# A change to a kernel

A Trainium2 kernel in raw Bass. Each change is traced through the code before it is run; then its result is given, and at the end why.

## The inputs

From the reference program:

~~~python
D_MODEL = 1024
BATCH = 1
SEQ = 1024
DEPTH = 2
GRID_W = 64
CTX_LEN = 256
Q_BLOCK = 128
ROPE_BASE = 10000.0
RMS_EPS = 1e-6
LN_EPS = 1e-5
MLA_HEADS = 8
MLA_Q_LORA = 384
MLA_KV_LORA = 256
MLA_NOPE = 64
MLA_ROPE = 32
MLA_V = 64
MLA_QK = MLA_NOPE + MLA_ROPE
MLA_SCALE = MLA_QK ** -0.5
HEAD_DIM = 64
GQA_HEADS = 8
GQA_KV_HEADS = 2
GQA_GROUP = GQA_HEADS // GQA_KV_HEADS
GQA_SCALE = HEAD_DIM ** -0.5
MIX_WIDTH = MLA_HEADS * MLA_V + GQA_HEADS * HEAD_DIM
IN_SPLITS = (MLA_Q_LORA,
             MLA_Q_LORA + MLA_KV_LORA,
             MLA_Q_LORA + MLA_KV_LORA + MLA_ROPE,
             MLA_Q_LORA + MLA_KV_LORA + MLA_ROPE + GQA_HEADS * HEAD_DIM,
             MLA_Q_LORA + MLA_KV_LORA + MLA_ROPE + (GQA_HEADS + GQA_KV_HEADS) * HEAD_DIM)
IN_COLS = MLA_Q_LORA + MLA_KV_LORA + MLA_ROPE + (GQA_HEADS + 2 * GQA_KV_HEADS) * HEAD_DIM
N_GROUPS = 4
EXPERTS_PER_GROUP = 8
N_EXPERTS = N_GROUPS * EXPERTS_PER_GROUP
TOP_K = 2
D_FF_EXPERT = 512
MOE_BLOCK = 128
def setup_inputs(seed: int = 0) -> dict:
    key = jax.random.key(seed)
    ks = jax.random.split(key, 26)
    f32 = jnp.float32
    L, D = DEPTH, D_MODEL
    def nrm(k, shape, scale):
        return jax.random.normal(k, shape, f32) * scale
    return {
        "x": nrm(ks[0], (BATCH, SEQ, D), 1.0),
        "c": nrm(ks[1], (BATCH, D), 1.0),
        "ctx": nrm(ks[2], (BATCH, CTX_LEN, D), 1.0),
        "c_ctx": nrm(ks[3], (D,), 1.0),
        "w_ada": nrm(ks[4], (L, D, 6 * D), D ** -0.5),
        "b_ada": nrm(ks[5], (L, 6 * D), 0.02),
        "w_in": nrm(ks[6], (L, D, IN_COLS), D ** -0.5),
        "g_q_a": 1.0 + nrm(ks[7], (L, MLA_Q_LORA), 0.02),
        "w_q_b": nrm(ks[8], (L, MLA_Q_LORA, MLA_HEADS * MLA_QK), MLA_Q_LORA ** -0.5),
        "g_kv_a": 1.0 + nrm(ks[9], (L, MLA_KV_LORA), 0.02),
        "w_kv_b": nrm(ks[10], (L, MLA_KV_LORA, MLA_HEADS * (MLA_NOPE + MLA_V)), MLA_KV_LORA ** -0.5),
        "g_gqa_q": 1.0 + nrm(ks[11], (L, HEAD_DIM), 0.02),
        "g_gqa_k": 1.0 + nrm(ks[12], (L, HEAD_DIM), 0.02),
        "w_o": nrm(ks[13], (L, MIX_WIDTH, D), MIX_WIDTH ** -0.5 * BETA),
        "ln1_g": 1.0 + nrm(ks[14], (L, D), 0.02),
        "ln1_b": nrm(ks[15], (L, D), 0.02),
        "w_router_grp": nrm(ks[16], (L, D, N_GROUPS), D ** -0.5),
        "b_router_grp": nrm(ks[17], (L, N_GROUPS), 0.01),
        "w_router_exp": nrm(ks[18], (L, D, N_EXPERTS), D ** -0.5),
        "b_router_exp": nrm(ks[19], (L, N_EXPERTS), 0.01),
        "w_gate": nrm(ks[20], (L, N_EXPERTS, D, D_FF_EXPERT), D ** -0.5),
        "w_up": nrm(ks[21], (L, N_EXPERTS, D, D_FF_EXPERT), D ** -0.5),
        "w_down": nrm(ks[22], (L, N_EXPERTS, D_FF_EXPERT, D), D_FF_EXPERT ** -0.5 * BETA),
        "ln2_g": 1.0 + nrm(ks[23], (L, D), 0.02),
        "ln2_b": nrm(ks[24], (L, D), 0.02),
    }
def setup_inputs(seed=0):
    import zlib
    import numpy as np
    out = dict(_drawn_inputs(seed))
    spreads = {}
    factors = {'ctx': 4.284,
     'g_q_a': 8.0,
     'g_kv_a': 8.0,
     'g_gqa_q': 8.0,
     'g_gqa_k': 8.0,
     'b_router_grp': 8.0,
     'b_router_exp': 6.266}
    for name, (base, spread) in spreads.items():
        noise = np.random.default_rng([zlib.crc32(name.encode()), seed]).standard_normal(out[name].shape)
        drawn = base * np.exp(spread * noise) if base else spread * noise
        out[name] = __import__('jax').numpy.asarray(drawn.astype(out[name].dtype))
    for name, factor in factors.items():
        out[name] = (out[name] * factor).astype(out[name].dtype)
    return out
~~~

## The kernel

This version passes the check below. Parts that the changes do not touch are left out, as marked.

~~~python
import numpy as np
import concourse.bass as bass
from concourse import mybir
from contextlib import ExitStack, contextmanager
F32 = mybir.dt.float32
I32 = mybir.dt.int32
F32R = mybir.dt.float32r
ALU = mybir.AluOpType
ACT = mybir.ActivationFunctionType
AX = mybir.AxisListType
P = 128
D = 1024
# ... lines 13 to 15 left out
KC = D // P
CT = CTX // P
LT = SEQ // P
NT = CT + LT
# ... lines 20 to 23 left out
H_MLA, QLORA, KVLORA, NOPE, ROPE, VD = 8, 384, 256, 64, 32, 64
QK = NOPE + ROPE
# ... lines 26 to 33 left out
Z_ALL = Z_V + H_KV * HD
NGRP, PER, NE, TOPK, FF = 4, 8, 32, 2, 512
# ... lines 36 to 43 left out
        self.eng, self.sem, self.base, self.n = eng, sem, 0, 0
    def start(self, base):
        self.base, self.n = base, 0
# ... lines 47 to 61 left out
def modulation(nc, A, S):
    NW, BUF = 512, 3
    with ExitStack() as cx:
# ... lines 65 to 81 left out
        def _(sp):
            for layer in range(DEPTH):
                w = A["w_ada"][layer].rearrange("(p a) n -> p a n", a=KC)
                with sp.Fori(0, per) as i:
                    for u in range(BUF):
                        if layer:
                            sp.wait_ge(mm_done, (i + layer * per - 1) * BUF + u + 1)
                            sp.dma_start(wt[:, u], w[:, :, bass.ds((i * BUF + u) * NW, NW)]).then_inc(w_full[u], 16)
                        else:
                            sp.wait_ge(mm_done, i * BUF)
                            sp.dma_start(wt[:, u], w[:, :, bass.ds((i * BUF + u) * NW, NW)]).then_inc(w_full[u], 16)
# ... lines 93 to 96 left out
        def _(act):
            act.dma_start(ccol[:, 0, :], A["c_ctx"].rearrange("(p a) -> p a", a=KC)).then_inc(small, 16)
            act.dma_start(ccol[:, 1, :], A["c"][0].rearrange("(p a) -> p a", a=KC)).then_inc(small, 16)
# ... lines 100 to 129 left out
def projections(nc, A, S, C, layer):
    last_layer = layer == DEPTH - 1
    ZW = Z_ALL // 3
    with ExitStack() as cx:
        new_semaphore = cx.enter_context(semaphores(nc))
        def sb(name, shape, dt=F32):
            return cx.enter_context(nc.sbuf_tensor(f"{name}{layer}", shape, dt))
        def sem(name):
            return new_semaphore(f"{name}{layer}")
        w_in = sb("w_in", [P, KC, Z_ALL])
# ... lines 140 to 146 left out
        hT = sb("hT", [P, KC, P])
# ... lines 148 to 152 left out
        qa = sb("qa", [P, 5, P])
        qaT = sb("qaT", [P, 5, P])
        q_tok = sb("q_tok", [P, H_MLA + 1, QK])
        k_tok = sb("k_tok", [P, H_MLA, QK])
# ... lines 157 to 171 left out
        zp = cx.enter_context(nc.psum_tensor(f"zp{layer}", [P, 3, 512], F32))
        up = cx.enter_context(nc.psum_tensor(f"up{layer}", [P, 3, 512], F32))
        w_loaded, x_loaded = sem("w_loaded"), sem("x_loaded")
# ... lines 175 to 183 left out
        PRE, A2, B1 = 8, 5, 16
# ... lines 185 to 187 left out
        def _(sp):
            def load_x(t):
                sp.dma_start(xt[:, :], S["x_s"].rearrange("(t p) n -> t p n", p=P)[bass.ds(t, 1)]
                             .rearrange("a p n -> p (a n)")).then_inc(x_loaded, 16)
            def store(t, ends=0):
                for b in range(2):
                    sp.wait_ge(freed[b], 1 + 6 * t + 6 - ends)
                for n in range(2):
                    sp.dma_start(S["q_mla"][bass.ds(t, 1), n].rearrange("a p h n -> p (a h) n"),
                                 qT[n][:, :, :].bitcast(F32)).then_inc(q_stored, 16)
                    sp.dma_start(S["k_mla"][n, :, :, bass.ds(t * P, P)], kT[n][:, :, :].bitcast(F32)).then_inc(q_stored, 16)
                sp.dma_start(S["q_gqa"][bass.ds(t, 1)].rearrange("a p h n -> p (a h) n"), gqT[:, :, :].bitcast(F32)).then_inc(q_stored, 16)
                sp.dma_start(S["k_gqa"][:, :, bass.ds(t * P, P)], gkT[:, :, :].bitcast(F32)).then_inc(q_stored, 16)
# ... lines 201 to 206 left out
            sp.dma_start(w_in[:, :, :], w).then_inc(w_loaded, 16)
            sp.dma_start(w_q[:, :, :], A["w_q_b"][layer].rearrange("(a p) n -> p a n", p=P)).then_inc(w_loaded, 16)
            sp.dma_start(w_kv[:, :, :], A["w_kv_b"][layer].rearrange("(a p) n -> p a n", p=P)).then_inc(w_loaded, 16)
# ... lines 210 to 219 left out
        def _(pool):
# ... lines 221 to 229 left out
            if layer == 0:
                nc.gpsimd.memset(C["zeros"][:, :], 0.0).then_inc(pool_step, 1)
                pool.wait_ge(pool_step, 1)
                pool.dma_start(S["xb"].rearrange("(b p) n -> p b n", p=P),
                               C["zeros"][:, :].unsqueeze(1).to_broadcast([P, NBP + 1, D])).then_inc(C["xb_zeroed"], 16)
            with pool.Fori(0, NT) as t:
# ... lines 236 to 243 left out
        def _(act):
            def part_a1(t, g):
                act.wait_ge(t_full, g + 1)
                act.wait_ge(z_full, 3 * t)
                for k in range(4):
                    ins = nc.scalar.activation(hT[:, k, :], tp[0][:, k, :], ACT.Identity,
                                               bias=modt[:, bass.ds(t, 1), 0, k:k + 1].rearrange("p a b -> p (a b)"),
                                               scale=modt[:, bass.ds(t, 1), 1, k:k + 1].rearrange("p a b -> p (a b)"))
                ins.then_inc(freed[0], 1)
            def part_a2(t):
                act.wait_ge(z_full, 3 * t + 1)
                nc.scalar.activation(z[:, 0:ZW], zp[:, 0, 0:ZW], ACT.Copy).then_inc(z_act, 1)
                act.wait_ge(z_act, t + 1)
                act.wait_ge(z_out, 2 * t + 1)
                nc.scalar.activation(junk[:, 0:QLORA], z[:, 0:QLORA], ACT.Square, scale=QLORA ** -0.5,
                                     accum_out=ms[:, 0:1]).then_inc(act_step, 1)
                act.wait_ge(act_step, 2 * t + 1)
                nc.scalar.activation(junk[:, 0:KVLORA], z[:, QLORA:Z_KR], ACT.Square, scale=KVLORA ** -0.5,
                                     accum_out=ms[:, 1:2]).then_inc(act_step, 1)
                act.wait_ge(norm_out, t + 1)
                nc.scalar.activation(qa[:, 0:3, :].rearrange("p a n -> p (a n)"), z[:, 0:QLORA], ACT.Copy,
                                     scale=rstd[:, 0:1])
                nc.scalar.activation(qa[:, 3:5, :].rearrange("p a n -> p (a n)"), z[:, QLORA:Z_KR], ACT.Copy,
                                     scale=rstd[:, 1:2]).then_inc(qa_ready, 1)
            def part_b1(t, g):
                act.wait_ge(t_full, g + 3)
                act.wait_ge(up_full, 4 * t)
                nc.scalar.activation(qaT[:, 0:3, :], tp[0][:, 0:3, :], ACT.Copy).then_inc(freed[0], 1)
                for n in range(2):
                    act.wait_ge(up_full, 4 * t + n + 1)
                    nc.scalar.activation(q_tok[:, 4 * n:4 * n + 4, :], up[:, n, 0:4 * QK].rearrange("p (h d) -> p h d", h=4),
                                         ACT.Copy, scale=MLA_SCALE).then_inc(up_act, 1)
                act.wait_ge(up_full, 4 * t + 3)
                kv = up[:, 2, :].rearrange("p (h d) -> p h d", h=4)
                nc.scalar.activation(k_tok[:, 0:4, 0:NOPE], kv[:, :, 0:NOPE], ACT.Copy)
                act.wait_ge(q_stored, 16 * NST * t)
                nc.scalar.activation(v[:, 0:4 * VD].rearrange("p (h d) -> p h d", h=4),
                                     kv[:, :, NOPE:NOPE + VD], ACT.Copy).then_inc(up_act, 1)
                act.wait_ge(dve_step, PRE + A2 + 6 + t * (A2 + B1))
                nc.scalar.activation(gq2[:, :, 0, :], g_tok[:, 0:H_GQA, :], ACT.Copy)
                nc.scalar.activation(gk2[:, 0, :, :, :], g_tok[:, H_GQA:G_ALL, :].unsqueeze(2).to_broadcast([P, H_KV, 2, HD]),
                                     ACT.Copy).then_inc(g_hi, 1)
            def part_b2(t, g):
                act.wait_ge(q_stored, 16 * NST * t)
                for n, dst in enumerate((kT, kT, qT, qT)):
                    act.wait_ge(t_full, g + 5 + n)
                    h0 = 4 * (n % 2)
                    nc.scalar.activation(dst[0][:, h0:h0 + 4, :], tp[n % 2][0:QK, :, :], ACT.Copy).then_inc(hi_done, 1)
                act.wait_ge(t_full, g + 9)
                nc.scalar.activation(gqT[:, 0:4, :], tp[0][:, :, :], ACT.Copy).then_inc(freed[0], 1)
                act.wait_ge(t_full, g + 11)
                nc.scalar.activation(gkT[:, 0:2, :], tp[0][:, 0:2, :], ACT.Copy).then_inc(freed[0], 1)
            act.wait_ge(prep, 128)
            nc.scalar.activation(modt[:, 0:CT], mod[:, 0:1].to_broadcast([P, CT, 2, KC]), ACT.Copy)
# ... lines 298 to 310 stand in the diff
        def _(dve):
            ch = Chain(dve, dve_step)
            def turn(dst, src, heads, half, table, tile):
                w = 4 * half
                cos = table[:, bass.ds(tile, 1), 0, :].to_broadcast([P, heads, w])
                sin = table[:, bass.ds(tile, 1), 1, :].to_broadcast([P, heads, w])
# ... lines 317 to 325 left out
            def part_a1(t, g):
                dve.wait_ge(t_full, g + 2)
                dve.wait_ge(z_full, 3 * t)
                for k in range(4, KC):
                    ins = nc.vector.tensor_scalar(hT[:, k, :], tp[1][:, k - 4, :],
                                                  modt[:, bass.ds(t, 1), 1, k:k + 1].rearrange("p a b -> p (a b)"),
                                                  modt[:, bass.ds(t, 1), 0, k:k + 1].rearrange("p a b -> p (a b)"),
                                                  ALU.mult, ALU.add)
                ins.then_inc(freed[1], 1)
            def part_b1(t, g):
# ... lines 336 to 340 left out
                r = q_tok[:, :, NOPE:QK]
# ... lines 342 to 344 left out
                nc.vector.tensor_copy(k_tok[:, 4:8, 0:NOPE], kv[:, :, 0:NOPE])
# ... lines 346 to 353 left out
                ch.link(nc.vector.tensor_copy(k_tok[:, :, NOPE:QK],
                                              q_tok[:, H_MLA:H_MLA + 1, NOPE:QK].to_broadcast([P, H_MLA, ROPE])))
            def part_a2(t):
                for n in (1, 2):
                    dve.wait_ge(z_full, 3 * t + n + 1)
                    nc.vector.tensor_copy(z[:, n * ZW:(n + 1) * ZW], zp[:, n, 0:ZW]).then_inc(z_out, 1)
                dve.wait_ge(z_out, 2 * t + 2)
                zg = z[:, Z_G:Z_V].rearrange("p (h d) -> p h d", d=HD)
                ch.link(nc.vector.scalar_tensor_tensor(sq[:, :, :], zg, 1.0 / HD, zg, ALU.mult, ALU.mult))
                nc.vector.tensor_reduce(ms[:, 2:2 + G_ALL], sq[:, :, :], AX.X, ALU.add).then_inc(norm_in, 1)
                ch.step(nc.vector.tensor_copy(vg[:, :], z[:, Z_V:Z_ALL]))
                ch.step(nc.vector.tensor_copy(q_tok[:, H_MLA, NOPE:QK], z[:, Z_KR:Z_G]))
                dve.wait_ge(norm_out, t + 1)
                ch.link(nc.vector.tensor_tensor(gn[:, :, :], zg,
                                                rstd[:, 2:2 + G_ALL].unsqueeze(2).to_broadcast([P, G_ALL, HD]), ALU.mult))
                ch.link(nc.vector.tensor_tensor(gn[:, :, :], gn[:, :, :], g_row[:, :, :], ALU.mult))
            def part_b2(t, g):
                dve.wait_ge(q_stored, 16 * NST * t)
                for n, dst in enumerate((kT, kT, qT, qT)):
                    h0 = 4 * (n % 2)
                    dve.wait_ge(hi_done, 4 * t + n + 1)
                    nc.vector.tensor_tensor(dst[1][:, h0:h0 + 4, :], tp[n % 2][0:QK, :, :],
# ... lines 376 to 386 left out
            dve.wait_ge(w_loaded, 48)
            dve.wait_ge(t_loaded, 32)
            for k in range(3):
                ch.step(nc.vector.tensor_scalar(w_q[:, k, :], w_q[:, k, :], g_col[:, k:k + 1], None, ALU.mult))
# ... lines 391 to 410 stand in the diff
        def _(pe):
            ident = C["ident"]
            def bank_free(b, n):
                pe.wait_ge(freed[b], n)
            def part_x(t, taken):
                pe.wait_ge(x_loaded, 16 * (t + 1))
                for b in range(2):
                    bank_free(b, taken)
# ... lines 419 to 446 stand in the diff
                for n in range(2):
                    if n == 0:
# ... lines 449 to 454 left out
                bank_free(1, taken + 1)
                for n, b in ((0, 2), (1, 0)):
                    if n == 1:
                        pe.wait_ge(up_act, 3 * t + 1)
                    for k in range(2):
# ... lines 460 to 486 stand in the diff
            part_heads(NT - 1, taken + 1)
def load_keys_values(nc, S, KV, sp):
# ... lines 489 to 495 left out
def attention(nc, S, C, KV, layer, tiles, kb, name):
# ... lines 497 to 500 left out
    assert GRP[-1][1] == kb
# ... lines 502 to 504 left out
    with ExitStack() as cx:
        new_semaphore = cx.enter_context(semaphores(nc))
        def sb(n, shape, dt=F32):
            return cx.enter_context(nc.sbuf_tensor(f"{n}_{name}{layer}", shape, dt))
        def sem(n):
            return new_semaphore(f"{n}_{name}{layer}")
        qm = [sb(f"qm{n}", [QK, 2, H_MLA, P], F32R) for n in range(2)]
# ... lines 512 to 518 left out
        ot = sb("ot", [P, 2, P])
# ... lines 520 to 533 left out
        def _(sp):
            def q_rows(t, n):
                return S["q_mla"][bass.ds(2 * t + first, 2), n].rearrange("a p h n -> p a h n")
            def body(t):
                if not isinstance(t, int):
                    sp.wait_ge(s_full, STEPS * (t - 1) + 2 * H_MLA)
                for n in range(2):
                    for a in range(2):
                        sp.dma_start(qm[n][:, a].bitcast(F32), S["q_mla"][bass.ds(2 * t + (first + a), 1), n]
                                     .rearrange("a p h n -> p (a h) n")).then_inc(qm_loaded, 16)
                if not isinstance(t, int):
                    sp.wait_ge(s_full, STEPS * t)
                for a in range(2):
                    sp.dma_start(qg[:, a].bitcast(F32), S["q_gqa"][bass.ds(2 * t + (first + a), 1)]
                                 .rearrange("a p h n -> p (a h) n")).then_inc(qg_loaded, 16)
                if isinstance(t, int) and KV["fresh"]:
                    load_keys_values(nc, S, KV, sp)
            body(0)
            if turns > 1:
                with sp.Fori(1, turns) as t:
# ... lines 554 to 634 left out
        def _(act):
# ... lines 636 to 641 left out
            def spread(t, unit):
                act.wait_ge(r_full, UNITS * t + unit + 1)
                act.wait_ge(o_out, UNITS * t + unit)
                nc.scalar.activation(rb[:, :], op[:, 1, :], ACT.Copy).then_inc(r_out, 1)
            with act.Fori(0, turns) as t:
                exponential(t, 0)
                for n in range(STEPS):
# ... lines 649 to 652 left out
                    if NG == 3:
# ... lines 654 to 657 left out
                        nc.scalar.activation(pt[:, unit % 2, lo:hi, hh, a * P:(a + 1) * P], tp[:, 0:hi - lo, :],
                                             ACT.Copy).then_inc(t_act, 1)
# ... lines 660 to 706 left out
        def _(pool):
            with pool.Fori(0, turns) as t:
                for unit in range(UNITS):
                    pool.wait_ge(o_out, UNITS * t + unit + 1)
                    for a in range(2):
                        pool.dma_start(S["o_s"][bass.ds(2 * t + (first + a), 1), :, unit, :].rearrange("a p n -> p (a n)"),
                                       ot[:, a, :]).then_inc(o_stored, 16)
# ... lines 714 to 728 left out
def mix_and_route(nc, A, S, C, LG, layer, stream):
# ... lines 730 to 733 left out
    with ExitStack() as cx:
        new_semaphore = cx.enter_context(semaphores(nc))
        def sb(n, shape):
            return cx.enter_context(nc.sbuf_tensor(f"mr_{n}_{name}", shape, F32))
        def sem(n):
            return new_semaphore(f"mr_{n}_{name}")
        w_o = sb("w_o", [P, KC, D])
        w_r = sb("w_r", [P, KC, NR])
        b_r = sb("b_r", [P, NR])
        bc = sb("bc", [P, 5, D])
        ot = sb("ot", [P, KC, P])
        xt = sb("xt", [P, D])
        oT = sb("oT", [P, KC, P])
# ... lines 747 to 749 left out
        hT = sb("hT", [P, KC, P])
# ... lines 751 to 755 left out
        tp = [cx.enter_context(nc.psum_tensor(f"mr_tp{b}_{name}", [P, 4, P], F32)) for b in range(2)]
        mp = cx.enter_context(nc.psum_tensor(f"mr_mp_{name}", [P, D], F32))
# ... lines 758 to 764 stand in the diff
        block = cx.enter_context(nc.Block())
        STEPS = 9
        def row(ap, t):
            return ap.rearrange("(t p) n -> t p n", p=P)[bass.ds(t + first, 1)].rearrange("a p n -> p (a n)")
        @block.sync
        def _(sp):
            def load(t):
                sp.dma_start(ot[:, :, :], S["o_s"][bass.ds(t + first, 1)].rearrange("a p c n -> p (a c) n")).then_inc(o_loaded, 16)
# ... lines 773 to 780 stand in the diff
            for n, part in enumerate((2, 3, 4)):
                c0 = layer * 6 * D + part * D
# ... lines 783 to 789 left out
            with pool.Fori(0, n_tiles) as t:
                pool_rstd(nc, pool, C, mv, veps, rstd, mv_ready, eps_done, rstd_ready, t)
        @block.scalar
        def _(act):
# ... lines 794 to 800 stand in the diff
            def load_x(t):
                act.dma_start(xt[:, :], row(S["x_s"], t)).then_inc(x_loaded, 16)
# ... lines 803 to 808 left out
            take_o(0)
            with act.Fori(1, n_tiles) as t:
                take_o(t)
# ... lines 812 to 819 left out
        def _(pe):
            def groups(src, t_taken):
                for b in range(2):
                    pe.wait_ge(t_act if b == 0 else t_dve, t_taken)
                    for k in range(4):
# ... lines 825 to 832 stand in the diff
                    for k in range(KC):
                        ins = nc.tensor.matmul(mp[:, n * 512:(n + 1) * 512], oT[:, k, :], w_o[:, k, n * 512:(n + 1) * 512],
                                               start=(k == 0), stop=(k == KC - 1))
                    ins.then_inc(mix_full, 1)
            def route(t, taken):
                pe.wait_ge(h_ready, t + 1)
                groups(h, taken)
                pe.wait_ge(t_act, taken + 1)
                pe.wait_ge(t_dve, taken + 1)
                for k in range(KC):
                    ins = nc.tensor.matmul(rp[:, 0:NR], hT[:, k, :], w_r[:, k, :], start=(k == 0), stop=(k == KC - 1))
                ins.then_inc(r_full, 1)
            pe.wait_ge(w_loaded, 16)
# ... lines 846 to 848 left out
            with pe.Fori(1, n_tiles) as t:
                mix(t)
                route(t - 1, t - 1)
            route(n_tiles - 1, n_tiles - 1)
# ... lines 853 to 862 stand in the diff
            def norm(t):
                ch.start(1 + STEPS * t)
                for n in range(2):
                    dve.wait_ge(mix_full, 2 * t + n + 1)
# ... lines 867 to 869 left out
                dve.wait_ge(x_loaded, 16 * (t + 1))
# ... lines 871 to 880 left out
                assert ch.n == STEPS - 1
                nc.vector.tensor_tensor(h[:, :], h[:, :], bc[:, 1, :], ALU.add).then_inc(h_ready, 1)
            def logits(t):
                dve.wait_ge(r_full, t + 1)
                ch.step(nc.vector.tensor_tensor(LG[:, bass.ds(t + first, 1), :].rearrange("p a n -> p (a n)"), rp[:, 0:NR],
# ... lines 886 to 895 stand in the diff
                norm(t)
            take_h(n_tiles - 1)
            ch.start(STEPS * n_tiles)
            logits(n_tiles - 1)
def routing(nc, S, C, R, layer):
    t0 = 0 if layer < DEPTH - 1 else CT
    nt = NT - t0
    nb = n_blocks(nt)
    MAXB = nt
    with ExitStack() as cx:
        new_semaphore = cx.enter_context(semaphores(nc))
        def sb(n, shape, dt=F32):
            return cx.enter_context(nc.sbuf_tensor(f"rt_{n}{layer}", shape, dt))
        def sem(n):
            return new_semaphore(f"rt_{n}{layer}")
        T = {k: sb(f"t_{k}", list(C["dram"][k].shape)) for k in ("rev", "edges", "block_no", "upto")}
# ... lines 912 to 921 left out
        oh = [sb(f"oh{k}", [P, nt, PER]) for k in range(TOPK)]
        sel = sb("sel", [P, nt, NGRP, PER])
        leg = sb("leg", [P, nt, PER])
        E = [sb(f"E{k}", [P, nt, NGRP, PER]) for k in range(TOPK)]
# ... lines 926 to 942 left out
        def _(sp):
            for k, tile in T.items():
                sp.dma_start(tile[(slice(None),) * len(tile.shape)], C["dram"][k]).then_inc(tables, 16)
# ... lines 946 to 963 left out
        def _(dve):
# ... lines 965 to 1014 left out
            for k in range(TOPK):
# ... lines 1016 to 1026 left out
        def _(pool):
            pool.wait_ge(h_loaded, 16)
            for k in range(TOPK):
                pool.wait_ge(idx_ready, k + 1)
                for t in range(nt):
                    pool.indirect_dma_start(S["xb"][:, :], bass.IndirectOffsetOnAxis(R["idx"][:, k, t:t + 1], 0),
                                            h[:, t, :], None, bounds_check=S["xb"].shape[0] - 1).then_inc(scattered, 16)
            pool.wait_ge(scattered, 16 * TOPK * nt)
def experts(nc, A, S, C, R, layer):
    nb = n_blocks(NT if layer < DEPTH - 1 else LT)
    turns = (nb + 1) // 2
    FC = FF // P
    with ExitStack() as cx:
        new_semaphore = cx.enter_context(semaphores(nc))
        def sb(n, shape):
            return cx.enter_context(nc.sbuf_tensor(f"ex_{n}{layer}", shape, F32))
        def sem(n):
            return new_semaphore(f"ex_{n}{layer}")
        wg = sb("wg", [P, 2, KC, FF])
        wu = sb("wu", [P, 2, KC, FF])
        wd = sb("wd", [P, 2, FC, D])
        xb = sb("xb", [P, 2, D])
        xT = sb("xT", [P, KC, P])
        sg = sb("sg", [P, FF])
        hm = sb("hm", [P, FF])
        hT = sb("hT", [P, FC, P])
# ... lines 1053 to 1055 left out
        gp = cx.enter_context(nc.psum_tensor(f"ex_gp{layer}", [P, FF], F32))
        vp = cx.enter_context(nc.psum_tensor(f"ex_vp{layer}", [P, FF], F32))
        yp = cx.enter_context(nc.psum_tensor(f"ex_yp{layer}", [P, D], F32))
# ... lines 1059 to 1065 stand in the diff
            return eng.value_load(R["blk"][0:1, 0:1], min_val=1, max_val=nb)
        @block.sync
        def _(sp):
            n = filled(sp)
            with sp.Fori(0, turns) as i:
                for u in range(2):
# ... lines 1072 to 1081 stand in the diff
        @block.gpsimd
        def _(pool):
            n = filled(pool)
            rows = S["xb"].rearrange("(b p) n -> b p n", p=P)
            pool.dma_start(xb[:, 0, :], rows[0]).then_inc(x_loaded[0], 16)
            with pool.Fori(0, turns) as i:
                for u in range(2):
                    b = 2 * i + u
                    with pool.If(b < n):
                        pool.wait_ge(x_turned, 2 * b)
                        pool.dma_start(xb[:, 1 - u, :], rows[bass.ds(b + 1, 1)].rearrange("a p n -> p (a n)")).then_inc(x_loaded[1 - u], 16)
                        pool.wait_ge(y_act, b + 1)
                        pool.wait_ge(y_dve, b + 1)
                        pool.dma_start(rows[bass.ds(b, 1)].rearrange("a p n -> p (a n)"), y[:, :]).then_inc(y_stored, 16)
            pool.wait_ge(y_stored, n * 16)
        @block.tensor
        def _(pe):
            def turn_x(u, loads, b):
                pe.wait_ge(x_loaded[u], 16 * loads)
                for k in range(2):
                    pe.wait_ge(xT_act if k == 0 else xT_dve, b)
                    for c in range(4):
                        ins = nc.tensor.transpose(tx[k][:, c, :], xb[:, u, bass.ts(4 * k + c, P)], C["ident"][:, :])
# ... lines 1105 to 1107 left out
            with pe.Fori(0, turns) as i:
                for u in range(2):
                    b = 2 * i + u
                    with pe.If(b < n):
# ... lines 1112 to 1115 left out
                        for k in range(KC):
                            ins = nc.tensor.matmul(gp[:, :], xT[:, k, :], wg[:, u, k, :], start=(k == 0), stop=(k == KC - 1))
# ... lines 1118 to 1120 left out
                        for k in range(KC):
                            ins = nc.tensor.matmul(vp[:, :], xT[:, k, :], wu[:, u, k, :], start=(k == 0), stop=(k == KC - 1))
# ... lines 1123 to 1125 left out
                        pe.wait_ge(hT_ready, b)
                        for c in range(FC):
                            ins = nc.tensor.transpose(th[:, c, :], hm[:, bass.ts(c, P)], C["ident"][:, :])
                        ins.then_inc(h_turned, 1)
                        pe.wait_ge(hT_ready, b + 1)
                        pe.wait_ge(d_loaded[u], 16 * (i + 1))
                        pe.wait_ge(y_act, b)
                        pe.wait_ge(y_dve, b)
                        for m in range(2):
# ... lines 1135 to 1141 stand in the diff
                act.wait_ge(x_turned, 2 * b + 1)
                nc.scalar.activation(xT[:, 0:4, :], tx[0][:, :, :], ACT.Copy).then_inc(xT_act, 1)
            n = filled(act)
            take_x(0)
            with act.Fori(0, turns) as i:
                for u in range(2):
                    b = 2 * i + u
                    with act.If(b < n):
                        act.wait_ge(g_full, b + 1)
# ... lines 1151 to 1157 stand in the diff
        def _(dve):
            def take_x(b):
                dve.wait_ge(x_turned, 2 * b + 2)
# ... lines 1161 to 1163 left out
            with dve.Fori(0, turns) as i:
                for u in range(2):
                    b = 2 * i + u
                    with dve.If(b < n):
                        dve.wait_ge(u_full, b + 1)
                        dve.wait_ge(silu_done, b + 1)
                        dve.wait_ge(h_turned, b)
                        nc.vector.tensor_tensor(hm[:, :], sg[:, :], vp[:, :], ALU.mult).then_inc(hm_ready, 1)
# ... lines 1172 to 1178 stand in the diff
    last = layer == DEPTH - 1
    t0 = CT if last else 0
    nt = NT - t0
    with ExitStack() as cx:
        new_semaphore = cx.enter_context(semaphores(nc))
        def sb(n, shape):
            return cx.enter_context(nc.sbuf_tensor(f"cb_{n}{layer}", shape, F32))
        def sem(n):
            return new_semaphore(f"cb_{n}{layer}")
        y = [sb(f"y{k}", [P, nt, D]) for k in range(TOPK)]
# ... lines 1189 to 1192 left out
        stats = sb("stats", [P, 2, 6])
        mv = sb("mv", [P, 2])
# ... lines 1195 to 1201 stand in the diff
        STEPS = 7
        @block.gpsimd
        def _(pool):
            for t in range(nt):
# ... lines 1206 to 1213 stand in the diff
            c0 = layer * 6 * D + 5 * D
            sp.dma_start(bc[:, 0, :], S["ada"][0, c0:c0 + D].partition_broadcast(P)).then_inc(w_loaded, 16)
            sp.dma_start(bc[:, 1, :], S["ada"][1, c0:c0 + D].partition_broadcast(P)).then_inc(w_loaded, 16)
            sp.dma_start(bc[:, 2, :], A["ln2_g"][layer].partition_broadcast(P)).then_inc(w_loaded, 16)
            sp.dma_start(bc[:, 3, :], A["ln2_b"][layer].partition_broadcast(P)).then_inc(w_loaded, 16)
            xs = S["x_s"].rearrange("(t p) n -> t p n", p=P)
            dst = (out[0] if last else S["x_s"]).rearrange("(t p) n -> t p n", p=P)
            with sp.Fori(0, nt) as t:
                sp.wait_ge(x_used, t)
                sp.dma_start(xt[:, :], xs[bass.ds(t + t0, 1)].rearrange("a p n -> p (a n)")).then_inc(x_loaded, 16)
                sp.wait_ge(x2_ready, t + 1)
                sp.dma_start(dst[bass.ds(t, 1)].rearrange("a p n -> p (a n)"), x2[:, :]).then_inc(out_stored, 16)
            sp.wait_ge(out_stored, 16 * nt)
        @block.vector
# ... lines 1228 to 1240 stand in the diff
                    ya, yc = (y[k][:, bass.ds(t, 1), :].rearrange("p a n -> p (a n)") for k in range(TOPK))
                    ch.link(nc.vector.tensor_scalar(u[:, :], ya, w[0], None, ALU.mult))
                    ch.link(nc.vector.scalar_tensor_tensor(u[:, :], yc, w[1], u[:, :], ALU.mult, ALU.add))
                    ch.link(nc.vector.tensor_tensor(u[:, :], u[:, :], bc[:, gate, :], ALU.mult))
                    dve.wait_ge(x_loaded, 16 * (t + 1))
# ... lines 1246 to 1254 left out
                    assert ch.n == STEPS
CONSTS = ("ident", "tri", "ones", "mhalf", "eps")
def backbone(nc, A, consts, out, stop=None):
    S = {}
    def dram(name, shape):
        S[name] = nc.dram_tensor(name, shape, F32, kind="Internal").ap()
    dram("x_s", [NT * P, D])
    dram("h_s", [NT * P, D])
    dram("o_s", [NT, P, KC, P])
    dram("ada", [2, DEPTH * 6 * D])
    dram("q_mla", [NT, 2, QK, H_MLA, P])
    dram("q_gqa", [NT, P, H_GQA, P])
    dram("k_mla", [2, QK, H_MLA, NT * P])
    dram("k_gqa", [P, 2 * H_KV, NT * P])
    dram("v_s", [NT * P, (H_MLA + H_KV) * VD])
    dram("xb", [(NBP + 1) * P, D])
    with ExitStack() as cx:
        C = {k: cx.enter_context(nc.sbuf_tensor(f"c_{k}", list(consts[k].shape), F32)) for k in CONSTS}
        C["dram"] = consts
        C["xb_zeroed"] = cx.enter_context(nc.semaphore("xb_zeroed"))
        R = {"lg": cx.enter_context(nc.sbuf_tensor("logits", [P, NT, NGRP + NE], F32)),
             "wt": cx.enter_context(nc.sbuf_tensor("weights", [P, TOPK, NT], F32)),
             "idx": cx.enter_context(nc.sbuf_tensor("slots", [P, TOPK, NT], I32)),
             "blk": cx.enter_context(nc.sbuf_tensor("blocks", [P, NB + 3], I32))}
        loaded = cx.enter_context(nc.semaphore("consts_loaded"))
        with nc.Block() as block:
            @block.sync
            def _(sp):
                for k in CONSTS:
                    n = len(consts[k].shape)
# ... lines 1285 to 1290 left out
        for layer in range(DEPTH):
# ... lines 1292 to 1296 left out
            with ExitStack() as kx:
                new_semaphore = kx.enter_context(semaphores(nc))
                KV = {"k_mla": [kx.enter_context(nc.sbuf_tensor(f"k_mla{n}_{layer}", [QK, H_MLA, NT * P], F32R)) for n in range(2)],
                      "k_gqa": kx.enter_context(nc.sbuf_tensor(f"k_gqa{layer}", [P, 2 * H_KV, NT * P], F32R)),
                      "v": kx.enter_context(nc.sbuf_tensor(f"v_all{layer}", [P, NT, (H_MLA + H_KV) * VD], F32)),
# ... lines 1302 to 1370 left out
~~~

## The check

Each version is built for the chip and then run in the instruction-level simulator with its race detector on. The run must end, and the outputs must be finite and agree with the reference within bounds. A version can fail by a data race, a semaphore race, a deadlock, NaN or inf, wrong values, a read of memory that it has not written, or a refusal by the build. The simulator fills memory that was never written with NaN and refuses most reads of bytes that still belong to an earlier tile.

## Change 1, to the kernel above

~~~diff
--- before.py
+++ after.py
@@ -298,13 +298,13 @@
             nc.scalar.activation(modt[:, CT:NT], mod[:, 1:2].to_broadcast([P, LT, 2, KC]), ACT.Copy).then_inc(modt_ready, 1)
             act.wait_ge(dve_step, PRE)
             part_a1(0, 0)
-            part_a2(0)
             with act.Fori(1, NT) as t:
                 g = 2 + TG * (t - 1)
                 part_a1(t, g)
+                part_a2(t - 1)
                 part_b1(t - 1, g)
-                part_a2(t)
                 part_b2(t - 1, g)
+            part_a2(NT - 1)
             part_b1(NT - 1, 2 + TG * (NT - 1) - 2)
             part_b2(NT - 1, 2 + TG * (NT - 1) - 2)
         @block.vector
@@ -391,20 +391,18 @@
             for k in range(2):
                 ch.step(nc.vector.tensor_scalar(w_kv[:, k, :], w_kv[:, k, :], g_col[:, 3 + k:4 + k], None, ALU.mult))
             assert ch.n == PRE
-            ch.start(PRE)
             part_a1(0, 0)
-            part_a2(0)
-            assert ch.n == A2
             with dve.Fori(1, NT) as t:
                 g = 2 + TG * (t - 1)
-                ch.start((t - 1) * (A2 + B1) + (PRE + A2))
+                ch.start((t - 1) * (A2 + B1) + PRE)
                 part_a1(t, g)
+                part_a2(t - 1)
+                assert ch.n == A2
                 part_b1(t - 1, g)
-                assert ch.n == B1
-                part_a2(t)
                 assert ch.n == A2 + B1
                 part_b2(t - 1, g)
-            ch.start(PRE + A2 + (NT - 1) * (A2 + B1))
+            ch.start(PRE + (NT - 1) * (A2 + B1))
+            part_a2(NT - 1)
             part_b1(NT - 1, 2 + TG * (NT - 1) - 2)
             part_b2(NT - 1, 2 + TG * (NT - 1) - 2)
         @block.tensor
@@ -419,28 +417,32 @@
                     for k in range(4):
                         ins = nc.tensor.transpose(tp[b][:, k, :], xt[:, bass.ts(4 * b + k, P)], ident[:, :])
                     ins.then_inc(t_full, 1)
-            def groups(t, jobs, taken):
+            def groups(jobs, taken, between=None):
                 for n, job in enumerate(jobs):
                     b = n % 2
                     bank_free(b, taken + n // 2)
                     for k, (src, rows) in enumerate(job):
                         ins = nc.tensor.transpose(tp[b][0:rows, k, :], src, ident[:, :])
                     ins.then_inc(t_full, 1)
-            def part_z(t, taken):
-                bank_free(0, taken + 1)
-                bank_free(1, taken + 1)
-                for n in range(3):
+                    if between:
+                        between(n)
+            def part_z(t, n, taken=None, chunks=range(KC)):
+                if taken is not None:
+                    bank_free(0, taken + 1)
+                    bank_free(1, taken + 1)
+                if 0 in chunks:
                     if n == 0:
                         pe.wait_ge(z_act, t)
                     else:
                         pe.wait_ge(z_out, 2 * t)
-                    for k in range(KC):
-                        ins = nc.tensor.matmul(zp[:, n, 0:ZW], hT[:, k, :], w_in[:, k, n * ZW:(n + 1) * ZW],
-                                               start=(k == 0), stop=(k == KC - 1))
+                for k in chunks:
+                    ins = nc.tensor.matmul(zp[:, n, 0:ZW], hT[:, k, :], w_in[:, k, n * ZW:(n + 1) * ZW],
+                                           start=(k == 0), stop=(k == KC - 1))
+                if KC - 1 in chunks:
                     ins.then_inc(z_full, 1)
             def part_b1(t, taken):
                 pe.wait_ge(qa_ready, t + 1)
-                groups(t, [[(qa[:, k, :], P) for k in range(3)], [(qa[:, k, :], P) for k in (3, 4)]], taken)
+                groups([[(qa[:, k, :], P) for k in range(3)], [(qa[:, k, :], P) for k in (3, 4)]], taken)
             def part_up(t, taken):
                 bank_free(0, taken + 1)
                 HW = 4 * QK
@@ -460,27 +462,29 @@
                         ins = nc.tensor.matmul(up[:, b, :], qaT[:, 3 + k, :], w_kv[:, k, n * 512:(n + 1) * 512],
                                                start=(k == 0), stop=(k == 1))
                     ins.then_inc(up_full, 1)
-            def part_heads(t, taken):
+            def part_heads(t, taken, between=None):
                 pe.wait_ge(dve_step, PRE + A2 + B1 + t * (A2 + B1))
                 pe.wait_ge(up_act, 3 * t + 3)
                 pe.wait_ge(up_dve, t + 1)
                 gg = gq2[:, :, :, :].bitcast(F32).rearrange("p h a d -> p (h a d)")
                 kk = gk2[:, :, :, :, :].bitcast(F32).rearrange("p a h b d -> p (a h b d)")
-                groups(t, [[(k_tok[:, h, :], QK) for h in range(4)], [(k_tok[:, h, :], QK) for h in range(4, 8)],
+                groups([[(k_tok[:, h, :], QK) for h in range(4)], [(k_tok[:, h, :], QK) for h in range(4, 8)],
                            [(q_tok[:, h, :], QK) for h in range(4)], [(q_tok[:, h, :], QK) for h in range(4, 8)],
                            [(gg[:, bass.ts(j, P)], P) for j in range(4)], [(gg[:, bass.ts(j, P)], P) for j in range(4, 8)],
-                           [(kk[:, bass.ts(j, P)], P) for j in range(2)], [(kk[:, bass.ts(j, P)], P) for j in range(2, 4)]], taken)
+                           [(kk[:, bass.ts(j, P)], P) for j in range(2)], [(kk[:, bass.ts(j, P)], P) for j in range(2, 4)]], taken, between)
             pe.wait_ge(dve_step, PRE)
             pe.wait_ge(w_loaded, 48)
             part_x(0, 0)
-            part_z(0, 0)
+            for n in range(3):
+                part_z(0, n, 0 if n == 0 else None)
             with pe.Fori(1, NT) as t:
                 taken = 1 + 6 * (t - 1)
                 part_x(t, taken)
+                part_z(t, 0, taken)
                 part_b1(t - 1, taken + 1)
                 part_up(t - 1, taken + 1)
-                part_z(t, taken)
-                part_heads(t - 1, taken + 2)
+                part_z(t, 1)
+                part_heads(t - 1, taken + 2, lambda k: part_z(t, 2, chunks=[k]))
             taken = 1 + 6 * (NT - 1)
             part_b1(NT - 1, taken)
             part_up(NT - 1, taken)
@@ -758,7 +762,7 @@
         rp = cx.enter_context(nc.psum_tensor(f"mr_rp_{name}", [P, 512], F32))
         w_loaded, v_loaded, o_loaded, x_loaded = sem("w_loaded"), sem("v_loaded"), sem("o_loaded"), sem("x_loaded")
         t_full, t_act, t_dve = sem("t_full"), sem("t_act"), sem("t_dve")
-        o_taken = [sem("o_taken_act"), sem("o_taken_dve")]
+        o_taken = sem("o_taken")
         mix_full, r_full, steps = sem("mix_full"), sem("r_full"), sem("steps")
         mv_ready, eps_done, rstd_ready = sem("mv_ready"), sem("eps_done"), sem("rstd_ready")
         x1_ready, h_ready, out_stored = sem("x1_ready"), sem("h_ready"), sem("out_stored")
@@ -773,8 +777,7 @@
             load(0)
             sp.dma_start(w_o[:, :, :], A["w_o"][layer].rearrange("(a p) n -> p a n", p=P)).then_inc(w_loaded, 16)
             with sp.Fori(1, n_tiles) as t:
-                for e in o_taken:
-                    sp.wait_ge(e, t)
+                sp.wait_ge(o_taken, t)
                 load(t)
         @block.gpsimd
         def _(pool):
@@ -794,7 +797,7 @@
             def take_o(t):
                 act.wait_ge(o_loaded, 16 * (t + 1))
                 act.wait_ge(mix_full, 2 * t)
-                nc.scalar.activation(oT[:, 0:4, :], ot[:, 0:4, :], ACT.Copy).then_inc(o_taken[0], 1)
+                nc.scalar.activation(oT[:, :, :], ot[:, :, :], ACT.Copy).then_inc(o_taken, 1)
             def take_h(t):
                 act.wait_ge(t_full, 2 * t + 1)
                 nc.scalar.activation(hT[:, 0:4, :], tp[0][:, :, :], ACT.Copy).then_inc(t_act, 1)
@@ -825,8 +828,7 @@
                         ins = nc.tensor.transpose(tp[b][:, k, :], src[:, bass.ts(4 * b + k, P)], C["ident"][:, :])
                     ins.then_inc(t_full, 1)
             def mix(t):
-                for e in o_taken:
-                    pe.wait_ge(e, t + 1)
+                pe.wait_ge(o_taken, t + 1)
                 if not isinstance(t, int):
                     pe.wait_ge(steps, STEPS * (t - 1) + 3)
                 for n in range(2):
@@ -853,10 +855,6 @@
         @block.vector
         def _(dve):
             ch = Chain(dve, steps)
-            def take_o(t):
-                dve.wait_ge(o_loaded, 16 * (t + 1))
-                dve.wait_ge(mix_full, 2 * t)
-                nc.vector.tensor_copy(oT[:, 4:8, :], ot[:, 4:8, :]).then_inc(o_taken[1], 1)
             def take_h(t):
                 dve.wait_ge(t_full, 2 * t + 2)
                 nc.vector.tensor_copy(hT[:, 4:8, :], tp[1][:, :, :]).then_inc(t_dve, 1)
@@ -886,10 +884,8 @@
                                                 b_r[:, :], ALU.add))
             dve.wait_ge(v_loaded, 144)
             ch.link(nc.vector.tensor_scalar(bc[:, 2, :], bc[:, 2, :], 1.0, None, ALU.add))
-            take_o(0)
             norm(0)
             with dve.Fori(1, n_tiles) as t:
-                take_o(t)
                 take_h(t - 1)
                 ch.start(STEPS * t)
                 logits(t - 1)
@@ -1059,7 +1055,7 @@
         g_loaded, u_loaded, d_loaded, x_loaded = ([sem(f"{n}_loaded{u}") for u in range(2)] for n in "gudx")
         x_turned, xT_act, xT_dve = sem("x_turned"), sem("xT_act"), sem("xT_dve")
         g_full, u_full, silu_done, hm_ready = sem("g_full"), sem("u_full"), sem("silu_done"), sem("hm_ready")
-        h_turned, hT_ready, y_full = sem("h_turned"), sem("hT_ready"), sem("y_full")
+        h_turned, hT_ready, y_full = sem("h_turned"), sem("hT_ready"), [sem("y_full0"), sem("y_full1")]
         y_act, y_dve, y_stored = sem("y_act"), sem("y_dve"), sem("y_stored")
         block = cx.enter_context(nc.Block())
         def filled(eng):
@@ -1072,10 +1068,8 @@
                     b = 2 * i + u
                     with sp.If(b < n):
                         e = sp.value_load(R["blk"][0:1, bass.ds(b + 1, 1)], min_val=0, max_val=NE - 1)
-                        sp.wait_ge(y_full, 2 * i)
                         w = [A[k][layer][bass.ds(e, 1)].rearrange("e (a p) n -> p (e a) n", p=P) for k in ("w_gate", "w_up", "w_down")]
-                        if u:
-                            sp.wait_ge(y_full, 2 * i)
+                        sp.wait_ge(y_full[u], i)
                         sp.dma_start(wg[:, u], w[0]).then_inc(g_loaded[u], 16)
                         sp.dma_start(wu[:, u], w[1]).then_inc(u_loaded[u], 16)
                         sp.dma_start(wd[:, u], w[2]).then_inc(d_loaded[u], 16)
@@ -1135,7 +1129,7 @@
                             for c in range(FC):
                                 ins = nc.tensor.matmul(yp[:, m * 512:(m + 1) * 512], hT[:, c, :], wd[:, u, c, m * 512:(m + 1) * 512],
                                                        start=(c == 0), stop=(c == FC - 1))
-                        ins.then_inc(y_full, 1)
+                        ins.then_inc(y_full[u], 1)
         @block.scalar
         def _(act):
             def take_x(b):
@@ -1151,7 +1145,7 @@
                         act.wait_ge(hm_ready, b)
                         nc.scalar.activation(sg[:, :], gp[:, :], ACT.Silu).then_inc(silu_done, 1)
                         take_x(b + 1)
-                        act.wait_ge(y_full, b + 1)
+                        act.wait_ge(y_full[u], i + 1)
                         act.wait_ge(y_stored, 16 * b)
                         nc.scalar.activation(y[:, 0:512], yp[:, 0:512], ACT.Copy).then_inc(y_act, 1)
         @block.vector
@@ -1172,7 +1166,7 @@
                         take_x(b + 1)
                         dve.wait_ge(h_turned, b + 1)
                         nc.vector.tensor_copy(hT[:, :, :], th[:, :, :]).then_inc(hT_ready, 1)
-                        dve.wait_ge(y_full, b + 1)
+                        dve.wait_ge(y_full[u], i + 1)
                         dve.wait_ge(y_stored, 16 * b)
                         nc.vector.tensor_copy(y[:, 512:D], yp[:, 512:D]).then_inc(y_dve, 1)
 def combine(nc, A, S, C, R, layer, out):
@@ -1195,7 +1189,7 @@
         veps = sb("veps", [P, 1])
         rstd = sb("rstd", [P, 1])
         filler = sb("filler", [P, 1])
-        gathered, w_loaded, x_loaded = sem("gathered"), sem("w_loaded"), sem("x_loaded")
+        gathered, w_loaded, x_loaded = [sem(f"gathered{t}") for t in range(nt)], sem("w_loaded"), sem("x_loaded")
         steps, mv_ready, eps_done, rstd_ready = sem("steps"), sem("mv_ready"), sem("eps_done"), sem("rstd_ready")
         x_used, x2_ready, out_stored = sem("x_used"), sem("x2_ready"), sem("out_stored")
         block = cx.enter_context(nc.Block())
@@ -1206,8 +1200,8 @@
                 for k in range(TOPK):
                     pool.indirect_dma_start(y[k][:, t, :], None, S["xb"][:, :],
                                             bass.IndirectOffsetOnAxis(R["idx"][:, k, t:t + 1], 0),
-                                            bounds_check=S["xb"].shape[0] - 1).then_inc(gathered, 16)
-            with pool.Fori(0, nt) as t:
+                                            bounds_check=S["xb"].shape[0] - 1).then_inc(gathered[t], 16)
+            for t in range(nt):
                 pool_rstd(nc, pool, C, mv, veps, rstd, mv_ready, eps_done, rstd_ready, t)
         @block.sync
         def _(sp):
@@ -1228,13 +1222,13 @@
         def _(dve):
             ch = Chain(dve, steps)
             dve.wait_ge(w_loaded, 64)
-            dve.wait_ge(gathered, 16 * TOPK * nt)
             for gate, first, n in ((0, 0, CT), (1, CT, LT)):
                 if last and gate == 0:
                     continue
                 done = 0 if last else first
-                with dve.Fori(0, n) as i:
+                for i in range(n):
                     t = i + done
+                    dve.wait_ge(gathered[t], 16 * TOPK)
                     ch.start((i + done) * STEPS)
                     dve.wait_ge(x2_ready, t)
                     w = [R["wt"][:, k, bass.ds(t, 1)] for k in range(TOPK)]
~~~

### Trace

1. Hunks in diff order.
 - projections ACT: `part_a2(t-1)` now follows `part_a1(t)` and precedes `part_b1(t-1)`; touches z, ms, qa, z_act, act_step, qa_ready.
 - projections DVE: same move; Chain bases; z, vg, q_tok, gn, dve_step, z_out.
 - projections PE: `part_z` split by column block and chunk; block 0 sits before `part_b1(t-1)`, block 1 after `part_up`, block 2 chunk by chunk inside `part_heads`; zp banks 0 to 2, z_full.
 - mix_and_route: oT copied whole by ACT; one `o_taken`.
 - experts: `y_full` becomes two semaphores; the SP weight wait is per slot.
 - combine: `gathered` becomes nt semaphores; DVE and Pool loops unrolled.

2. dve_step counts. `part_a2` has sq link, vg step, q_tok step and two gn links: 5 = A2. Old increments ran A2(0), B1(0), A2(1), B1(1); the new order gives the same sequence. At t=1 the base is 8, after a2 13, after b1 29; at t=2 the base is 29. At the end `PRE + (NT-1)*(A2+B1)` = 8+9*21 = 197, which is where tile 8 ended. ACT waits for 8+5+6+21t and PE for 29+21t, both still meaning tile t's b1. `part_a1` does not use the chain, so dropping `ch.start(PRE)` is harmless and the asserts 5 and 21 hold.

3. tp banks and freed. Increments on freed[b] per tile are a1, b1, four heads; the order a1(t), b1(t-1), heads(t-1) is unchanged. At t=1 taken=1: part_x needs 1 (a1(0)), part_z block 0 needs 2 (a1(1)), b1 uses taken+1 = 2, heads start at 3. At t=2 taken=7. z matmuls never increment t_full, so g stays valid. The prologue passes 0 for n=0; `taken is not None` accepts 0, so it waits freed 1 on both banks, and blocks 1 and 2 follow in PE order.

4. Can PE write a zp bank still being read? Block 0 of tile t waits `z_act >= t`, which ACT reaches after copying bank 0 of tile t-1. Blocks 1 and 2 wait `z_out >= 2t`, which DVE reaches after both its copies of tile t-1. At t=1 the values are 1 and 2; at t=9 they are 9 and 18. The three blocks are 512 fp32 wide, one bank each, so PE in bank 0 while DVE drains banks 1 and 2 is no collision. That question closes.

5. Does interleaving chunks with transposes break the accumulation? Chunk k runs after group k, k=0..7, with start only at 0 and stop only at 7; eight groups give all eight chunks. The Trainium skill's PSUM page says a first matmul clears bits only over the bank it writes. The transposes write the tp banks, so zp bank 2 keeps its bits. z_full rises once, at chunk 7.

6. hT lifetime. `part_a1(t+1)` on both engines waits z_full `3*(t+1)`, which includes block 2 of tile t. So hT is stable through the late chunks, since PE matmuls complete in program order.

7. z overlap is the suspicious one: ZW = 1440/3 = 480, and ACT reads z[384:640], whose upper part DVE writes. Could DVE's a2(t) overwrite z[480:960] before ACT finishes qa of tile t-1? DVE waits z_full 3t+2, that is block 1 of tile t. On PE block 1 follows `part_b1(t-1)`, which waits `qa_ready >= t`, so ACT's reads have ended. Block 0, which moved ahead of qa_ready, releases only ACT's own write to z[0:480]; ACT has by then passed t_full for b1(t-1), which also follows qa_ready. Both sides are ordered.

8. qa(t-1) is written after ACT's b2(t-2) waited later t_full values, so PE's reads of the old qa are over. rstd: the next tile's norm_in and act_step come after each reader in its own engine's order. ms: ACT and DVE rewrite it for the next tile only after their own norm_out waits. q_tok row 8 and gn are DVE internal, with links before b1 reads them. How vg leaves is in left-out lines; its write is now later relative to b2, after more waits, not fewer.

9. Cycle check, t=1. ACT a1(1) needs z_full 3, produced by the prologue, where z_act and z_out waits are 0. PE x(1), z0(1) need freed 2 and z_act 1; ACT reaches z_act 1 right after a1(1). ACT then needs z_out 1 from DVE a2(0), which needs z_full 2, already there. Norm on Pool follows, then qa_ready 1 releases PE b1(0), up(0), z1(1) with z_out 2 already given, and heads. Block 2 in the heads waits on nothing new. After the last trip a2(9) needs z_full 30, complete after t=9's heads, and the epilogue gives b1(9) its qa. Pool's remaining lines are left out; its input increments keep their numbers. No cycle appears.

10. mix_and_route. ACT reads ot[:, :, :] after o_loaded 16(t+1), and writes oT after mix_full 2t, when both column halves of tile t-1 are done. SP reloads ot after o_taken t, PE reads after o_taken t+1. DVE's dropped waits guarded only its own half; norm keeps its mix_full waits. An ACT Copy of 1024 SBUF columns is legal.

11. experts. For slot u, block 2i+u reloads after `y_full[u] >= i`, that is after block 2(i-1)+u ended. At i=0 it is 0, at i=1 it is 1. The increment sits on PE's last matmul of the block, so earlier reads of wg[u], wu[u] and wd[u] are over. ACT and DVE wait i+1. Filled blocks are a prefix (`b < n`), so no count is skipped. Only one load per slot is in flight on each loaded semaphore.

12. combine. `gathered[t]` gets two increments of 16 and DVE waits 32: full count only. This respects the skill's DMA warning that an intermediate value names no bytes. Layer 0: t = 0,1 then 2..9, nt=10; last layer: t=0..7, nt=8, no index out of range. Every semaphore is waited before the block ends. `bass.ds(t, 1)` with an integer is already used by attention's `body(0)`. The chain starts at 7t as before; `pool_rstd` is left out and receives an integer. Semaphores grow by one in experts and at most nine in combine.

13. Weighing. Nothing printed fails. The riskiest new access is DVE's overwrite of z[480:640] while ACT reads the tile before; it closes through `pe.wait_ge(qa_ready, t + 1)` in `part_b1`, ahead of block 1. The remaining risk lies in left-out lines of Pool and SP. The forecast is that the version passes.

Verdict before the run: it passes the check (chance of passing: 88 in 100).

### Result

The version failed with a data race.

~~~text
PsumBankConflict: PSUM bank conflict (core 0): PE WRITE(mr_mp_ctx0) and the earlier DVE READ(mr_mp_ctx0) both use PSUM bank 2, partitions 0-31, and nothing orders them: the earlier instruction is DVE instruction #1212 and engine PE is only synchronized with DVE instructions through #1211.
Prior Instruction I-4955 : DVE TensorTensor wait:S[mr_mix_full_ctx0]>=1 out=[dt.float32@mr_u_ctx0_set:[[1024, 128], [1, 512]]] in=[dt.float32@mr_mp_ctx0_set:[[1024, 128], [1, 512]], dt.float32@mr_bc_ctx0_set:[[5120, 128], [1, 512]]] op=AluOpType.mult  update:S[mr_steps_ctx0]++1
Current Instruction I-4889 :  PE Matmult wait:S[mr_o_taken_ctx0]>=2 out=[dt.float32@mr_mp_ctx0_set:[[1024, 128], [1, 512]]] in=[dt.float32@mr_w_o_ctx0_set:[[8192, 128], [1, 512]], dt.float32@mr_oT_ctx0_set:[[1024, 128], [1, 128]]] start_tensor_calc=True stop_tensor_calc=False tile_size=(128, 128) tile_position=(0, 0) 
~~~

## Trying a fix

In `mix(1)` of `ctx0`, PE's first matmul overwrites `mp[:, 0:512]` while DVE's TensorTensor #1212 of `norm(0)` may still read it; PE is synchronized only through #1211. The matmul carries `o_taken >= 2` and no `steps` wait. Context has CT = 2 tiles, so `Fori(1, n_tiles)` makes one trip and likely yields the plain integer 1; `not isinstance(t, int)` then skips `pe.wait_ge(steps, STEPS * (t - 1) + 3)`. Formerly DVE's `take_o(1)` followed `norm(0)`, so its `o_taken` increment supplied the order. Removing it exposed the skip. PE needs `steps >= 3`: one for `bc`, two for the column-half reads. Excluding only tile 0 supplies that and keeps the ACT-only copy. The other printed int guards are in attention, untouched.

~~~diff
--- before.py
+++ after.py
@@ -830,5 +830,5 @@
             def mix(t):
                 pe.wait_ge(o_taken, t + 1)
-                if not isinstance(t, int):
+                if not isinstance(t, int) or t > 0:
                     pe.wait_ge(steps, STEPS * (t - 1) + 3)
                 for n in range(2):
~~~

At integer t=1 PE now waits `steps >= 3`, after both DVE reads of tile 0; a loop register keeps its wait and tile 0 keeps none. The two `mp` reads of `norm(0)` need only `mix(0)` and loads, so no cycle arises. The count 3 rests on left-out lines having one increment per half, which the message and the `1 + STEPS * t` base support. Unreached expert and combine changes remain the larger risk, though their printed counts close. Chance of passing: 86 in 100.

The patched version passed the check.

The pass confirms that t reached `mix` as the integer 1, because the patched condition differs only for a positive integer. It does not show each `steps` increment in the left-out lines, on which the count 3 partly rests. The patched version was not run on a chip. The patch cures the fault and gives up no part of the change; the earlier `o_taken[1]` wait already put PE behind all of `norm(0)`. A separate DVE semaphore, raised after the `mp` reads and awaited by PE, would also serve.

## Why change 1 failed

Two engines may not use one PSUM bank and quadrant unordered; the check enforces this, and the Trainium skill's PSUM page states the same hazard. Before the change, DVE's `take_o(1)`, queued behind `norm(0)`, ordered PE after the reads.

A chip can be harmed: the page says that nothing arbitrates and that colliding readers mostly get wrong data. Without overlap in time, an early overwrite would still corrupt tile 0.

The trace in hindsight. Step 10 stopped too early, at sentences that hold as far as they go: "DVE's dropped waits guarded only its own half; norm keeps its mix_full waits." It followed `ot` and `oT` but did not ask who frees `mp` for the next `mix(t)`. It treated the removed block as a set of waits, although PE also used its increment, `.then_inc(o_taken[1], 1)`. The `mix_full` waits of `norm` order reads after writes, not the next write after the reads.

One of the two guards at the head of `mix` is conditional on `isinstance(t, int)`, so the type of t in a loop with a single trip needed asking. Attention's `body(0)` shows the same test used for an integer tile.

Step 13's "Nothing printed fails" is false, and rested in part on step 10. It ranked the z overlap as the riskiest access and left the rest of the risk to Pool and SP, while the fault lay between PE and DVE.

To carry over. When a change deletes an increment or moves it to another engine, list every buffer whose reuse it ordered through its old engine's queue, and test any remaining conditional wait in the cases where its condition leaves it out, such as a loop with a single trip here.
